# A change to a kernel

A Trainium2 kernel in Tile for eight cores. Each change is traced through the code before it is run; then its result is given, and at the end why.

## The inputs

From the reference program:

~~~python
D_MODEL = 1024
BATCH = 1
SEQ = 1024
DEPTH = 1
N_META = 16
CHUNK = 128
META_PAD = (-N_META) % CHUNK
RET_HEADS = 8
RET_DK = 64
RET_DV = 128
RET_QK_W = RET_HEADS * RET_DK
RET_V_W = RET_HEADS * RET_DV
MLA_HEADS = 8
MLA_Q_RANK = 384
MLA_KV_RANK = 256
MLA_NOPE = 64
MLA_ROPE = 32
MLA_DV = 64
MLA_QK = MLA_NOPE + MLA_ROPE
D_FF = ((-(-8 * D_MODEL // 3) + 255) // 256) * 256
ROPE_BASE = 10000.0
RMS_EPS = 1e-6
GN_EPS = 1e-5
SPLIT_SIZES = (RET_QK_W, RET_QK_W, RET_V_W, RET_V_W, MLA_Q_RANK, MLA_KV_RANK, MLA_ROPE, D_MODEL, D_MODEL)
SPLIT_IDX = tuple(int(s) for s in np.cumsum(SPLIT_SIZES)[:-1])
D_IN = int(sum(SPLIT_SIZES))
kernel_name = "hybrid_retention_mla_gated_encoder"
_drawn_inputs = setup_float32
def setup_float32(seed: int = 0) -> dict:
    key = jax.random.key(0)
    ks = jax.random.split(key, 24)
    f32 = jnp.float32
    def nrm(k, shape, fan_in):
        return jax.random.normal(k, shape, f32) * (fan_in ** -0.5)
    def gain(k, shape):
        return 1.0 + 0.02 * jax.random.normal(k, shape, f32)
    h_idx = jnp.arange(RET_HEADS, dtype=f32)
    gamma = 1.0 - 2.0 ** (-5.0 - h_idx)
    decay_base = jnp.log(-jnp.log(gamma))
    return {
        'x': jax.random.normal(ks[0], (BATCH, SEQ, D_MODEL), f32),
        'meta_tokens': jax.random.normal(ks[1], (N_META, D_MODEL), f32),
        'norm_mix_w': gain(ks[2], (DEPTH, D_MODEL)),
        'w_in': nrm(ks[3], (DEPTH, D_MODEL, D_IN), D_MODEL),
        'ret_decay_fwd': decay_base[None] + 0.05 * jax.random.normal(ks[4], (DEPTH, RET_HEADS), f32),
        'ret_decay_bwd': decay_base[None] + 0.05 * jax.random.normal(ks[5], (DEPTH, RET_HEADS), f32),
        'ret_gn_w': gain(ks[6], (DEPTH, RET_V_W)),
        'w_ret_out': nrm(ks[7], (DEPTH, RET_V_W, D_MODEL), RET_V_W),
        'mla_q_norm_w': gain(ks[8], (DEPTH, MLA_Q_RANK)),
        'w_uq': nrm(ks[9], (DEPTH, MLA_Q_RANK, MLA_HEADS * MLA_QK), MLA_Q_RANK),
        'mla_kv_norm_w': gain(ks[10], (DEPTH, MLA_KV_RANK)),
        'w_uk': nrm(ks[11], (DEPTH, MLA_KV_RANK, MLA_HEADS * MLA_NOPE), MLA_KV_RANK),
        'w_uv': nrm(ks[12], (DEPTH, MLA_KV_RANK, MLA_HEADS * MLA_DV), MLA_KV_RANK),
        'w_mla_out': nrm(ks[13], (DEPTH, MLA_HEADS * MLA_DV, D_MODEL), MLA_HEADS * MLA_DV),
        'w_o': nrm(ks[14], (DEPTH, D_MODEL, D_MODEL), D_MODEL),
        'norm_ffn_w': gain(ks[15], (DEPTH, D_MODEL)),
        'w_ffn_gate': nrm(ks[16], (DEPTH, D_MODEL, D_FF), D_MODEL),
        'w_ffn_up': nrm(ks[17], (DEPTH, D_MODEL, D_FF), D_MODEL),
        'w_ffn_down': nrm(ks[18], (DEPTH, D_FF, D_MODEL), D_FF),
        'norm_final_w': gain(ks[19], (D_MODEL,)),
    }
def setup_float32(seed=0):
    import zlib
    import numpy as np
    out = dict(_drawn_inputs(seed))
    spreads = {}
    factors = {'norm_mix_w': 3.718,
     'ret_gn_w': 7.971,
     'mla_q_norm_w': 8.0,
     'mla_kv_norm_w': 8.0,
     'norm_ffn_w': 12.805,
     'norm_final_w': 8.057}
    for name, (base, spread) in spreads.items():
        noise = np.random.default_rng([zlib.crc32(name.encode()), seed]).standard_normal(out[name].shape)
        drawn = base * np.exp(spread * noise) if base else spread * noise
        out[name] = __import__('jax').numpy.asarray(drawn.astype(out[name].dtype))
    for name, factor in factors.items():
        out[name] = (out[name] * factor).astype(out[name].dtype)
    return out
def setup_inputs():
    return {k: jnp.asarray(v).astype(jnp.bfloat16) for k, v in setup_float32(0).items()}
~~~

## The kernel

This version passes the check below.

~~~python
from contextlib import ExitStack
import numpy as np
import concourse.bass as bass
from concourse import mybir
F32, BF, FP16 = mybir.dt.float32, mybir.dt.bfloat16, mybir.dt.float16
AF, OP, AX = mybir.ActivationFunctionType, mybir.AluOpType, mybir.AxisListType
GROUP = [list(range(8))]
T, D, FF, NM = 1024, 1024, 2816, 16
SC = 96.0 ** -0.5
def input_shard_spec():
    m = ("core_a", "core_b", "hbm")
    return {
        "x": (None, m, None),
        "w_uq": (None, None, m),
        "w_uk": (None, None, m),
        "w_uv": (None, None, m),
        "ret_decay_fwd": (None, m),
        "ret_decay_bwd": (None, m),
        "ret_gn_w": (None, m),
    }
def rope_table(dim):
    half = dim // 2
    inv = (10000.0 ** (-np.arange(half, dtype=np.float32) / half)).astype(np.float32)
    ang = np.arange(T + NM, dtype=np.float32)[:, None] * inv[None, :]
    c, s = np.cos(ang), np.sin(ang)
    return np.stack([c, c], 1), np.stack([-s, s], 1)
def constants():
    rc, rs = rope_table(64)
    mc, ms = rope_table(32)
    ret = np.concatenate([rc[:, 0], rs.reshape(-1, 64)], 1)
    mla = np.concatenate([mc.reshape(-1, 32), ms.reshape(-1, 32)], 1)
    p = np.arange(128)
    cols = np.stack([127 - p, p, p + 1, 128 - p, np.maximum(15 - p, 0), 0 * p, 0 * p, 0 * p], 1)
    dec = np.concatenate([p[None] - p[:, None], cols], 1)
    cs = (np.concatenate([mla[16:, 0:32].T, mla[16:, 32:64].T], 0) * SC).astype(np.float16)
    rot = ret[16:].reshape(8, 128, 96).transpose(1, 0, 2).reshape(128, 768)
    rot = np.concatenate([rot, dec], 1).astype(np.float16)
    return ret[:16].astype(np.float16), mla.astype(np.float32), cs, rot
def kernel(tc, ins, outs):
    nc = tc.nc
    E = mybir.EngineType
    with (
        tc.sbuf_pool(name="sb", bufs=1) as sb,
        tc.psum_pool(name="ps", bufs=1) as ps,
        tc.manual_schedule(engines={E.PE, E.Activation, E.DVE, E.Pool, E.SP}),
    ):
        body(tc, nc, sb, ps, ins, outs[0])
def body(tc, nc, sb, ps, ins, out):
    ret_np, mla_np, cs_np, rot_np = constants()
    c_ret = nc.inline_tensor(ret_np, name="c_ret")
    c_mla = nc.inline_tensor(mla_np, name="c_mla")
    c_cs = nc.inline_tensor(cs_np, name="c_cs")
    c_rot = nc.inline_tensor(rot_np, name="c_rot")
    c_id16 = nc.inline_tensor(np.eye(128, dtype=np.float16), name="c_id16")
    w_in = ins["w_in"][0].rearrange("(k p) n -> p k n", p=128)
    SYNC = mybir.DependencyInfo(mybir.DependencyClass.Sync, mybir.DependencyReason.DATA)
    flat = lambda ap: ap.rearrange("p t f -> p (t f)")
    v4 = lambda ap: ap.rearrange("p (b t) -> p b t", t=128)
    big = lambda name: ps.tile([128, 2, 512], F32, name=name, tag="big", bufs=2)
    mm = lambda name: ps.tile([128, 512], F32, name=name, tag="mm", bufs=4)
    tr = lambda name: ps.tile([128, 1024], FP16, name=name, tag="mm", bufs=4)
    half = lambda hf: slice(4 * hf, 4 * hf + 4)
    cols = lambda c: slice(512 * c, 512 * c + 512)
    opened, streams = [], []
    def exchange(shared, sems=1):
        if opened:
            opened.pop().__exit__(None, None, None)
        cm = tc.collective(replica_groups=GROUP, shared_outs=shared, sems=sems, stream=len(streams))
        streams.append(cm)
        cc = cm.__enter__()
        opened.append(cm)
        return cc
    bulk = []
    def load(dst, src, bound=True):
        d = nc.sync.dma_start(out=dst, in_=src)
        if len(bulk) >= 3 and bound:
            tc.add_manual_dep(d.ins, bulk[-3].name, SYNC, reason="bounded prefetch")
        bulk.append(d.ins)
        return d
    def behind(d, trig):
        tc.add_manual_dep(d.ins, trig.ins.name, SYNC, reason="behind the exchange")
        return d
    def small(dst, src, eng):
        return eng.dma_start(out=dst, in_=src, allow_slow_non_contiguous=True)
    vec = lambda v, k: v[0].rearrange("(k p) -> p k", p=128)
    x_meta = sb.tile([16, D], BF, name="x_meta", tag="sA")
    nc.gpsimd.dma_start(out=x_meta[:], in_=ins["meta_tokens"][:, :])
    x_own = sb.tile([128, D], BF, name="x_own")
    nc.sync.dma_start(out=x_own[:], in_=ins["x"][0])
    id16 = sb.tile([128, 128], FP16, name="id16")
    nc.sync.dma_start(out=id16[:], in_=c_id16[:, :])
    nwr = sb.tile([8, 2, 128], BF, name="nwr")
    nc.sync.dma_start(out=nwr[:, 0, :], in_=ins["norm_mix_w"][0].rearrange("(k p) -> k p", p=128))
    wh = sb.tile([128, 8, 384], BF, name="wh", tag="wh")
    wc = sb.tile([128, 8, 672], BF, name="wc", tag="W")
    for cs in (slice(384, 672), slice(0, 384)):
        for i in range(2):
            nc.sync.dma_start(out=wc[:, 4 * i:4 * i + 4, cs], in_=w_in[:, 4 * i:4 * i + 4, 3072 + cs.start:3072 + cs.stop])
    ucall = sb.tile([128, 8, D], FP16, name="ucall", tag="U")
    call = sb.tile([128, 8, 768], FP16, name="call", tag="C")
    oall = sb.tile([128, 8, 64], FP16, name="oall")
    yall = sb.tile([128, 8, 128], FP16, name="yall")
    gt = sb.tile([128, 8, 256], FP16, name="gt")
    cc0 = exchange([ucall[:], call[:], oall[:], yall[:], gt[:]], sems=8)
    pid = nc.partition_id()
    mrot_own = sb.tile([128, 64], F32, name="mrot_own")
    small(mrot_own[:], c_mla[bass.ds(pid * 128 + 16, 128), :], nc.gpsimd)
    qkw = sb.tile([128, 6], BF, name="qkw")
    small(qkw[:, 0:3], ins["mla_q_norm_w"][0].rearrange("(p k) -> p k", k=3), nc.sync)
    small(qkw[:, 3:5], ins["mla_kv_norm_w"][0].rearrange("(p k) -> p k", k=2), nc.sync)
    small(qkw[:, 5:6], ins["ret_gn_w"][0].rearrange("(p o) -> p o", o=1), nc.sync)
    wuq = sb.tile([128, 3, 96], BF, name="wuq")
    nc.sync.dma_start(out=wuq[:], in_=ins["w_uq"][0].rearrange("(p k) n -> p k n", k=3))
    wukv = sb.tile([128, 2, 2, 64], BF, name="wukv")
    small(wukv[:, 0], ins["w_uk"][0].rearrange("(p k) n -> p k n", k=2), nc.sync)
    small(wukv[:, 1], ins["w_uv"][0].rearrange("(p k) n -> p k n", k=2), nc.sync)
    def head_weights(parts, ks=slice(0, 8)):
        for off, base, n in parts:
            d = nc.sync.dma_start(out=wh[:, ks, off:off + n], in_=w_in[:, ks, bass.ds(pid * n + base, n)])
        return d
    head_weights(((0, 0, 64), (64, 512, 64)))
    qcs = sb.tile([128, T], FP16, name="qcs")
    nc.sync.dma_start(out=qcs[64:128, :], in_=c_cs[:, :])
    head_weights(((128, 1024, 128),), slice(0, 2))
    nhalf = sb.tile([128, 8], F32, name="nhalf")
    nc.vector.memset(nhalf[:], -0.5)
    eps = sb.tile([128, 1], F32, name="eps")
    nc.vector.memset(eps[:], 1e-6)
    root0 = sb.tile([128, 1], F32, name="root0")
    nc.scalar.activation(root0[:], eps[:], AF.Sqrt)
    ones = sb.tile([128, 128], FP16, name="ones")
    nc.vector.memset(ones[:], 1.0)
    cnat = sb.tile([128, 768], FP16, name="cnat")
    nc.vector.memset(cnat[:, 640:704], 0.0)
    nc.vector.memset(qcs[0:64, :], SC)
    av = sb.tile([128, 9, 65], FP16, name="av")
    nc.vector.memset(av[:, :, 64:65], 1.0)
    ak2 = sb.tile([97, T + NM], FP16, name="ak2")
    nc.gpsimd.memset(ak2[96:97, :], 1.0)
    st = sb.tile([128, 8, 128], F32, name="st", tag="gd")
    nc.vector.memset(st[64:128, 0, :], 0.0)
    cmn = sb.tile([16, 384], FP16, name="cmn")
    nc.vector.memset(cmn[:, 256:320], 0.0)
    def rstd(dst, ms, eps, n=1, p=128):
        tmp = sb.tile([128, 8], F32, name="rtmp", bufs=4)
        nc.vector.tensor_scalar(tmp[:p, :n], ms, 1.0, eps, op0=OP.mult, op1=OP.add)
        return nc.gpsimd.tensor_tensor(dst, tmp[:p, :n], nhalf[:p, :n], op=OP.pow)
    def rsqrt(dst, a, b):
        root = sb.tile([128, 1], F32, name="root", bufs=2)
        nc.scalar.activation(root[:], a, AF.Sqrt, bias=b)
        nc.vector.reciprocal(dst, root[:])
    junk = lambda: sb.tile([128, D], BF, name="junk", bufs=1)
    junkm = sb.tile([16, D], BF, name="junkm", tag="P")
    junkv = lambda: sb.tile([128, 512], BF, name="junkv", bufs=1)
    warm = lambda n: [nc.tensor.matmul(pw[:, 0:128], ones[:], ones[:], start=True, stop=True) for _ in range(n)]
    pw = mm("warm")
    warm(34)
    sso = sb.tile([128, 4], F32, name="sso")
    nc.scalar.activation(junk()[:, 0:512], x_own[:, 0:512], AF.Square, scale=1.0 / 32, accum_out=sso[:, 0:1])
    nc.vector.scalar_tensor_tensor(junkv()[:], x_own[:, 512:1024], 1.0 / D, x_own[:, 512:1024], op0=OP.mult, op1=OP.mult, accum_out=sso[:, 1:2])
    nwf = sb.tile([128, 2, 8], F32, name="nwf")
    r_own = sb.tile([128, 2], F32, name="r_own")
    rt = sb.tile([128, 1], F32, name="rt")
    nc.vector.tensor_scalar(rt[:], sso[:, 1:2], 1e-6, None, op0=OP.add)
    rsqrt(r_own[:, 0:1], sso[:, 0:1], rt[:])
    nc.gpsimd.dma_start(out=nwr[:, 1, :], in_=ins["norm_ffn_w"][0].rearrange("(k p) -> k p", p=128))
    mrotm = sb.tile([16, 64], F32, name="mrotm")
    nc.gpsimd.dma_start(out=mrotm[:], in_=c_mla[0:16, :])
    wfr = sb.tile([1, D], BF, name="wfr")
    nc.gpsimd.dma_start(out=wfr[:], in_=ins["norm_final_w"].rearrange("(o d) -> o d", o=1))
    nc.tensor.matmul(pw[:, 256:264], nwr[:, 0, :], id16[0:8, 0:8], start=True, stop=True)
    nc.vector.tensor_copy(nwf[:, 0, :], pw[:, 256:264])
    dg = sb.tile([128, 128], FP16, name="dg", bufs=2)
    nc.vector.tensor_scalar(dg[:], id16[:], r_own[:, 0:1], None, op0=OP.mult)
    uT = sb.tile([128, 8, 128], FP16, name="uT")
    pto = [mm("pt_own0"), mm("pt_own1")]
    for k in range(8):
        nc.tensor.matmul(pto[k // 4][:, 128 * (k % 4):128 * (k % 4) + 128], x_own[:, 128 * k:128 * k + 128], dg[:], start=True, stop=True)
    nc.vector.tensor_tensor(uT[:, 4:8, :], v4(pto[1][:]), nwf[:, 0, 4:8].unsqueeze(2).to_broadcast((128, 4, 128)), op=OP.mult)
    for k in range(4):
        nc.scalar.activation(uT[:, k, :], pto[0][:, 128 * k:128 * k + 128], AF.Copy, scale=nwf[:, 0, k:k + 1])
    nc.vector.scalar_tensor_tensor(junkm[:], x_meta[:], 1.0 / D, x_meta[:], op0=OP.mult, op1=OP.mult, accum_out=sso[0:16, 3:4])
    rstd(r_own[0:16, 1:2], sso[0:16, 3:4], 1e-6, p=16)
    def rope(dst, src, cos, sin, shape, eng, dt=F32):
        p, n, h = shape
        a, b = (sb.tile([128, 4 if h == 32 else 1, 2, h], dt, name=f"rope_{i}{h}", bufs=3)[:p, :n] for i in "ab")
        eng.tensor_tensor(a, src, cos, op=OP.mult)
        for i in range(2):
            eng.tensor_tensor(b[:, :, i, :], src[:, :, 1 - i, :], sin[:, :, i, :], op=OP.mult)
        eng.tensor_tensor(dst, a, b, op=OP.add)
    h16 = lambda ap: ap.rearrange("p (n a h) -> p n a h", n=1, a=2)
    pck, pcq = mm("pck"), mm("pcq")
    for k in (0, 1, 4, 5, 6, 7, 2, 3):
        nc.tensor.matmul(pck[:, 0:288], uT[:, k, :], wc[:, k, 384:672], start=k == 0, stop=k == 3)
    for k in range(8):
        nc.tensor.matmul(pcq[:, 0:384], uT[:, k, :], wc[:, k, 0:384], start=k == 0, stop=k == 7)
    ss = sb.tile([128, 4], F32, name="ss_c")
    rc = sb.tile([128, 4], F32, name="r_c")
    qkwf = sb.tile([128, 6], F32, name="qkwf")
    pack = sb.tile([128, 768], FP16, name="pack")
    nc.scalar.activation(junk()[:, 0:256], pck[:, 0:256], AF.Square, scale=1.0 / 16, accum_out=ss[:, 1:2])
    rsqrt(rc[:, 1:2], ss[:, 1:2], eps[:])
    pmaj = lambda ap, k: ap.rearrange("p (j k) -> p j k", k=k)
    kmaj = lambda ap, k: ap.rearrange("p (k j) -> p j k", k=k)
    nc.scalar.copy(kmaj(cnat[:, 384:640], 2), pmaj(pck[:, 0:256], 2))
    dgk = sb.tile([128, 128], FP16, name="dg", bufs=2)
    nc.vector.tensor_scalar(dgk[:], id16[:], rc[:, 1:2], None, op0=OP.mult)
    rope(h16(cnat[:, 704:736]), h16(pck[:, 256:288]), h16(mrot_own[:, 0:32]), h16(mrot_own[:, 32:64]), (128, 1, 16), nc.vector)
    warm(4)
    ptk, ptq = mm("pt_ck"), mm("pt_cq")
    for j in range(2):
        nc.tensor.matmul(ptk[:, 128 * j:128 * j + 128], cnat[:, 384 + 128 * j:512 + 128 * j], dgk[:], start=True, stop=True)
    nc.vector.tensor_copy(pack[:, 384:640], ptk[:, 0:256])
    nc.vector.tensor_copy(cnat[:, 736:768], cnat[:, 704:736])
    inc = cc0.remote_dma_broadcast_einops(call[:, :, 384:640], pack[:, 384:640], remote_sem=cc0.sems[0], repeat="R p f -> S p R f")
    nc.scalar.activation(junk()[:, 0:384], pcq[:, 0:384], AF.Square, scale=384.0 ** -0.5, accum_out=ss[:, 0:1])
    rsqrt(rc[:, 0:1], ss[:, 0:1], eps[:])
    nc.scalar.copy(kmaj(cnat[:, 0:384], 3), pmaj(pcq[:, 0:384], 3))
    nc.scalar.activation(ss[:, 3:4], eps[:], AF.Exp)
    dgq = sb.tile([128, 128], FP16, name="dg", bufs=2)
    nc.vector.tensor_scalar(dgq[:], id16[:], rc[:, 0:1], None, op0=OP.mult)
    dgm = sb.tile([16, 16], FP16, name="dgm")
    nc.vector.tensor_scalar(dgm[:], id16[0:16, 0:16], r_own[0:16, 1:2], None, op0=OP.mult)
    warm(14)
    for j in range(3):
        nc.tensor.matmul(ptq[:, 128 * j:128 * j + 128], cnat[:, 128 * j:128 * j + 128], dgq[:], start=True, stop=True)
    ptr = mm("pt_kr")
    nc.tensor.matmul(ptr[:, 0:128], cnat[:, 640:768], id16[:], start=True, stop=True)
    uTm = sb.tile([128, 8, 16], FP16, name="uTm")
    pt = mm("pt_meta")
    for k in range(8):
        nc.tensor.matmul(pt[:, 16 * k:16 * k + 16], x_meta[:, 128 * k:128 * k + 128], dgm[:], start=True, stop=True)
    nc.vector.tensor_copy(pack[:, 0:384], ptq[:, 0:384])
    incq = cc0.remote_dma_broadcast_einops(call[:, :, 0:384], pack[:, 0:384], remote_sem=cc0.sems[4], repeat="R p f -> S p R f")
    nc.vector.tensor_copy(pack[64:128, 640:768], ptr[64:128, 0:128])
    inck = cc0.remote_dma_broadcast_einops(call[64:128, :, 640:768], pack[64:128, 640:768], remote_sem=cc0.sems[7], repeat="R p f -> S p R f")
    wf_bc = sb.tile([128, D], BF, name="wf_bc")
    def spread():
        pwf = big("pwf")
        for a in range(2):
            nc.tensor.matmul(pwf[:, a, :], ones[0:1, :], wfr[0:1, cols(a)], start=True, stop=True)
        nc.scalar.copy(wf_bc[:].rearrange("p (a f) -> p a f", a=2), pwf[:])
    spread()
    warm(4)
    nc.vector.tensor_tensor(uTm[:], pt[:, 0:128].rearrange("p (k t) -> p k t", k=8), nwf[:, 0, :].unsqueeze(2).to_broadcast((128, 8, 16)), op=OP.mult)
    idn = sb.tile([128, 128], FP16, name="idn")
    mid_w = nc.gpsimd.tensor_scalar(idn[:], id16[:], -1.0, None, op0=OP.mult)
    behind(head_weights(((128, 1024, 128),), slice(2, 8)), mid_w)
    gnh = sb.tile([128, 1], F32, name="gnh")
    nc.vector.tensor_copy(qkwf[:], qkw[:])
    nc.gpsimd.tensor_scalar(gnh[:], qkwf[:, 5:6], 0.5, None, op0=OP.mult)
    wuqs = sb.tile([128, 3, 128], FP16, name="wuqs")
    wukvs = sb.tile([128, 2, 128], FP16, name="wukvs")
    for i in range(2):
        nc.vector.tensor_tensor(wukvs[:, :, 64 * i:64 * i + 64], wukv[:, i], qkwf[:, 3:5].unsqueeze(2).to_broadcast((128, 2, 64)), op=OP.mult)
    nc.vector.tensor_tensor(wuqs[:, :, 0:96], wuq[:], qkwf[:, 0:3].unsqueeze(2).to_broadcast((128, 3, 96)), op=OP.mult)
    nc.vector.tensor_copy(wuqs[:, :, 96:112], wuqs[:, :, 80:96])
    nc.vector.tensor_copy(wuqs[:, :, 112:128], wuqs[:, :, 64:80])
    pcm = mm("pcm")
    for k in range(8):
        nc.tensor.matmul(pcm[0:16, 0:288], uTm[:, k, :], wc[:, k, 384:672], start=k == 0, stop=k == 7)
    nc.scalar.activation(junk()[0:16, 0:256], pcm[0:16, 0:256], AF.Square, scale=1.0 / 16, accum_out=ss[0:16, 2:3])
    rstd(rc[0:16, 2:3], ss[0:16, 2:3], 1e-6, p=16)
    sel = sb.tile([128, 96], FP16, name="sel")
    nc.gpsimd.tensor_copy(sel[:], id16[:, 0:96])
    nc.gpsimd.tensor_copy(sel[96:128, 64:96], id16[96:128, 96:128])
    inc0 = [cc0.remote_dma_broadcast_einops(ucall[:, :, cols(a)], flat(uT[:])[:, cols(a)], remote_sem=cc0.sems[(1, 6)[a]], repeat="R p f -> S p R f")
            for a in range(2)]
    cc0.wait_inc(cc0.sems[0], inc, acquire=[call[:, :, 384:640]], expected_ns=3000)
    cc0.wait_inc(cc0.sems[7], inck, acquire=[call[64:128, :, 640:768]], expected_ns=3500)
    cc0.wait_inc(cc0.sems[4], incq, acquire=[call[:, :, 0:384]], expected_ns=5500)
    for a in range(2):
        cc0.wait_inc(cc0.sems[(1, 6)[a]], inc0[a], acquire=[ucall[:, :, cols(a)]], expected_ns=8500 + 2500 * a)
    ifirst = sb.tile([128, 1], F32, name="ifirst")
    first_w = nc.gpsimd.tensor_copy(ifirst[:], eps[:])
    xTo = sb.tile([128, 2, 512], BF, name="xTo")
    def x_transposed():
        ptw = mm("ptw")
        nc.tensor.matmul(ptw[:, 0:8], nwr[:, 1, :], id16[0:8, 0:8], start=True, stop=True)
        nc.vector.tensor_copy(nwf[:, 1, :], ptw[:, 0:8])
        for a in range(2):
            ptx = mm("ptx")
            for b in range(4):
                k = 4 * a + b
                nc.tensor.matmul(ptx[:, 128 * b:128 * b + 128], x_own[:, 128 * k:128 * k + 128], id16[:], start=True, stop=True)
            nc.scalar.copy(xTo[:, a, :], ptx[:])
    behind(head_weights(((256, 2048, 128),)), first_w)
    crotm = sb.tile([16, 96], FP16, name="crotm")
    behind(nc.sync.dma_start(out=crotm[:], in_=c_ret[:, :]), first_w)
    dcy = sb.tile([128, 2], BF, name="dcy")
    for i, key in enumerate(("ret_decay_fwd", "ret_decay_bwd")):
        small(dcy[:, i:i + 1], ins[key][0:1, 0:1].to_broadcast((128, 1)), nc.sync)
    crd = sb.tile([128, 904], FP16, name="crd")
    nc.sync.dma_start(out=crd[:], in_=c_rot[:, :])
    crot = crd[:, 0:768].rearrange("p (t f) -> p t f", t=8)
    cdec = crd[:, 768:904]
    def ring(name, k, n, src, at=None, bound=True):
        at = sb.tile([128, 4096], BF, name=name, tag="ring", bufs=10) if at is None else at
        r = at[:, :k * n].rearrange("p (k n) -> p k n", k=k)
        for h in range(2):
            load(r[:, h * k // 2:(h + 1) * k // 2], src[:, h * k // 2:(h + 1) * k // 2], bound)
        return r
    wg = ring("wg", 8, 256, w_in[:, :, bass.ds(pid * 256 + 3744, 256)])
    wro, wmo, wo = ([ring(f"{key}{i}", 4, D, ins[key][0].rearrange("(k p) n -> p k n", p=128)[:, 4 * i:4 * i + 4, :]) for i in range(n)]
                    for key, n in (("w_ret_out", 2), ("w_mla_out", 1), ("w_o", 2)))
    FCH = [(512 * i, min(512, FF - 512 * i)) for i in range(6)]
    w_gate = ins["w_ffn_gate"][0].rearrange("(k p) n -> p k n", p=128)
    w_up = ins["w_ffn_up"][0].rearrange("(k p) n -> p k n", p=128)
    w_down = ins["w_ffn_down"][0].rearrange("(k p) n -> p k n", p=128)
    prj = sb.tile([128, 9, 256], FP16, name="prj", tag="P")
    def meta_ret():
        pmm = mm("pmm")
        for k in range(8):
            nc.tensor.matmul(pmm[0:16, 0:256], uTm[:, k, :], wh[:, k, 0:256], start=k == 0, stop=k == 7)
        nc.scalar.copy(prj[0:16, 8, 0:256], pmm[0:16, 0:256])
    cmeta = sb.tile([128, 3, 16], FP16, name="cmeta")
    rgt = sb.tile([128, 8, 128], FP16, name="rgt", tag="rgt")
    sg = sb.tile([128, 8, 128], FP16, name="sg", tag="sg")
    qkr = sb.tile([128, 9, 128], FP16, name="qkr")
    qfb = sb.tile([128, 8, 128], FP16, name="qfb", tag="qfb")
    kfb = sb.tile([128, 9, 128], FP16, name="kfb", tag="kfb")
    ed = sb.tile([128, 4], F32, name="ed")
    dm = sb.tile([128, 128], F32, name="dm")
    mask = sb.tile([128, 128], F32, name="mask")
    wv = sb.tile([128, 8], F32, name="wv")
    wks = sb.tile([128, 8], F32, name="wks")
    r4 = lambda ap: ap.rearrange("p t (b h) -> p t b h", b=2)
    def rot(p, t0, n, c, tab, eng):
        ts, cs = slice(t0, t0 + n), slice(c, c + 64)
        rope(r4(qkr[:p, ts, cs]), r4(prj[:p, ts, cs]), tab[:, :, 0:32].unsqueeze(2).to_broadcast((p, n, 2, 32)), r4(tab[:, :, 32:96]), (p, n, 32), eng, FP16)
    def ret_proj(t):
        pm = mm("pm")
        for k in range(8):
            nc.tensor.matmul(pm[:, 0:256], ucall[:, t, 128 * k:128 * k + 128], wh[:, k, 0:256], start=k == 0, stop=k == 7)
        nc.scalar.copy(prj[:, t, :], pm[:, 0:256])
    pms = [None, None]
    def ret_part(i, a):
        if a == 0:
            pms[i] = mm("pms")
        for j in range(2):
            for k in range(4 * a, 4 * a + 4):
                nc.tensor.matmul(pms[i][:, 256 * j:256 * j + 256], ucall[:, 2 * i + j, 128 * k:128 * k + 128], wh[:, k, 0:256], start=j + k == 0, stop=j + k == 8)
        if a:
            nc.scalar.copy(prj[:, 2 * i:2 * i + 2, :], pms[i][:].rearrange("p (t f) -> p t f", t=2))
    phg = [None, None]
    def ret_g(hf, part=None):
        if not part:
            phg[hf] = mm("phg")
        for i in range(4) if part is None else (2 * part, 2 * part + 1):
            for k in range(8):
                nc.tensor.matmul(phg[hf][:, 128 * i:128 * i + 128], ucall[:, 4 * hf + i, 128 * k:128 * k + 128], wh[:, k, 256:384], start=k == 0, stop=k == 7)
        if part != 0:
            nc.scalar.activation(rgt[:, half(hf), :], v4(phg[hf][:]), AF.Tanh, scale=0.5)
    def decays_a():
        nc.scalar.activation(ed[:, 0:2], dcy[:], AF.Exp)
        nc.gpsimd.tensor_copy(ed[0:64, 2:3], ed[0:64, 0:1])
        nc.gpsimd.tensor_copy(ed[64:128, 2:3], ed[64:128, 1:2])
        for c, e in ((0, 0), (1, 1), (2, 0), (3, 1), (4, 0)):
            nc.gpsimd.tensor_scalar(wv[:, c:c + 1], cdec[:, 128 + c:129 + c], ed[:, e:e + 1], None, op0=OP.mult)
        nc.gpsimd.tensor_scalar(wv[:, 5:6], ed[:, 2:3], 128.0, None, op0=OP.mult)
        nc.gpsimd.tensor_scalar(ed[:, 3:4], ed[:, 1:2], -1.0, None, op0=OP.mult)
    def decays_c():
        nc.vector.tensor_scalar(dm[:], cdec[:, 0:128], ed[:, 0:1], None, op0=OP.mult)
        nc.vector.scalar_tensor_tensor(dm[:], cdec[:, 0:128], ed[:, 3:4], dm[:], op0=OP.mult, op1=OP.max)
        nc.scalar.activation(mask[:], dm[:], AF.Exp, scale=-1.0)
    def decays_b():
        nc.scalar.activation(wv[:, 0:6], wv[:, 0:6], AF.Exp, scale=-1.0)
        nc.gpsimd.tensor_scalar(wks[:, 0:5], wv[:, 0:5], 0.125, None, op0=OP.mult)
        rot(16, 8, 1, 64, crotm[:].unsqueeze(1), nc.gpsimd)
        nc.gpsimd.tensor_scalar(kfb[0:16, 8, 0:64], qkr[0:16, 8, 64:128], wks[0:16, 4:5], None, op0=OP.mult)
    def ret_rot(hf):
        hs = half(hf)
        rot(128, 4 * hf, 4, 64, crot[:, hs], nc.vector)
        for i in range(2):
            nc.vector.tensor_scalar(kfb[:, hs, 64 * i:64 * i + 64], qkr[:, hs, 64:128], wks[:, i:i + 1], None, op0=OP.mult)
        rot(128, 4 * hf, 4, 0, crot[:, hs], nc.gpsimd)
    def ret_q(hf):
        hs = half(hf)
        for i in range(2):
            nc.vector.tensor_scalar(qfb[:, hs, 64 * i:64 * i + 64], qkr[:, hs, 0:64], wv[:, 2 + i:3 + i], None, op0=OP.mult)
    def ret_sg(hf):
        hs = half(hf)
        nc.vector.scalar_tensor_tensor(sg[:, hs, :], rgt[:, hs, :], 1.0, v4(phg[hf][:]), op0=OP.add, op1=OP.mult)
    keys = call[:, :, 640:768]
    aq = sb.tile([128, T], FP16, name="aq")
    aq2 = sb.tile([97, T], FP16, name="aq2")
    mx = sb.tile([128, 8], F32, name="mx")
    mxm = sb.tile([128, 8], F32, name="mxm")
    nm = sb.tile([128, 8], FP16, name="nm")
    on = sb.tile([128, 8, 64], FP16, name="on")
    pTT = []
    rs_o = sb.tile([128, 8], F32, name="rs_o")
    def meta_c():
        nc.vector.tensor_scalar(kmaj(cmn[:, 0:256], 2), pmaj(pcm[0:16, 0:256], 2), rc[0:16, 2:3], None, op0=OP.mult)
        rope(h16(cmn[:, 320:352]), h16(pcm[0:16, 256:288]), h16(mrotm[:, 0:32]), h16(mrotm[:, 32:64]), (16, 1, 16), nc.vector)
        nc.vector.tensor_copy(cmn[:, 352:384], cmn[:, 320:352])
    def meta_t():
        pt = tr("pt_cm")
        for j in range(3):
            nc.tensor.transpose(pt[:, 16 * j:16 * j + 16], cmn[:, 128 * j:128 * j + 128], id16[0:16, 0:16])
        nc.vector.tensor_copy(flat(cmeta[:]), pt[:, 0:48])
    def mla_q(hf):
        pq = mm("pq")
        for k in range(3):
            nc.tensor.matmul(pq[:], wuqs[:, k, :], call[:, half(hf), 128 * k:128 * k + 128], start=k == 0, stop=k == 2)
        nc.vector.tensor_tensor(aq[:, cols(hf)], pq[:], qcs[:, cols(hf)], op=OP.mult)
    def mla_k(hf):
        pk = mm("pk")
        for k in range(2):
            nc.tensor.matmul(pk[0:64, :], wukvs[:, k, 0:64], call[:, half(hf), 384 + 128 * k:512 + 128 * k], start=k == 0, stop=k == 1)
        nc.scalar.copy(keys[0:64, half(hf), :], v4(pk[0:64, :]))
    def mla_km():
        pk = mm("pk")
        for k in range(2):
            nc.tensor.matmul(pk[0:64, 0:16], wukvs[:, k, 0:64], cmeta[:, k, :], start=k == 0, stop=k == 1)
        nc.scalar.copy(cmeta[0:64, 2, :], pk[0:64, 0:16])
        pv = mm("pvm")
        for k in range(2):
            nc.tensor.matmul(pv[0:16, 0:64], cmeta[:, k, :], wukvs[:, k, 64:128], start=k == 0, stop=k == 1)
        nc.scalar.copy(av[0:16, 8, 0:64], pv[0:16, 0:64])
    def mla_mm():
        psm = mm("psm")
        for t in range(8):
            nc.tensor.matmul(psm[:, 16 * t:16 * t + 16], aq[:, 128 * t:128 * t + 128], cmeta[:, 2, :], start=True, stop=True)
        nc.vector.reduce_max(out=mxm[:], in_=psm[:, 0:128].rearrange("p (t m) -> p t m", t=8), axis=AX.X)
    def mla_ak2():
        nc.gpsimd.tensor_copy(ak2[0:96, 0:T].rearrange("p (t f) -> p t f", t=8), keys[0:96])
        nc.gpsimd.tensor_copy(ak2[0:96, T:T + NM], cmeta[0:96, 2, :])
    def mla_max(t):
        pS = big("pS")
        for j in range(2):
            nc.tensor.matmul(pS[:, j, :], aq[:, 128 * t:128 * t + 128], keys[:, 4 * j:4 * j + 4, :], start=True, stop=True)
        nc.vector.reduce_max(out=mx[:, t:t + 1], in_=pS[:], axis=AX.XY)
        if t % 4 == 3:
            nc.vector.tensor_tensor(nm[:, half(t // 4)], mx[:, half(t // 4)], mxm[:, half(t // 4)], op=OP.max)
    def mla_sel(hf):
        p2 = mm("p2")
        nc.tensor.matmul(p2[0:96, :], sel[:], aq[:, cols(hf)], start=True, stop=True)
        nc.scalar.copy(aq2[0:96, cols(hf)], p2[0:96, :])
    def mla_row(hf):
        pr = mm("pr")
        for i in range(4):
            t = 4 * hf + i
            nc.tensor.matmul(pr[96:97, 128 * i:128 * i + 128], nm[:, t:t + 1], idn[:], start=True, stop=True)
        nc.vector.tensor_copy(aq2[96:97, cols(hf)], pr[96:97, :])
    def mla_exp(hf, j):
        if j == 0:
            pTT.append(sb.tile([128, 9, 512], FP16, name=f"pT{hf}", tag="W"))
        pS = big("pST")
        for a in range(2):
            kt = 2 * j + a
            nc.tensor.matmul(pS[:, a, :], ak2[0:97, 128 * kt:128 * kt + 128], aq2[:, cols(hf)], start=True, stop=True)
        nc.scalar.activation(pTT[hf][:, 2 * j:2 * j + 2, :], pS[:], AF.Exp)
    def mla_expm(hf):
        pS = mm("pSm")
        nc.tensor.matmul(pS[0:16, :], ak2[0:97, T:T + NM], aq2[:, cols(hf)], start=True, stop=True)
        nc.scalar.activation(pTT[hf][0:16, 8, :], pS[0:16, :], AF.Exp)
    def mla_v():
        pv = mm("pv")
        pvv = pv[:].rearrange("p (t f) -> p t f", t=8)
        for t in range(8):
            for k in range(2):
                nc.tensor.matmul(pvv[:, t, :], call[:, t, 384 + 128 * k:512 + 128 * k], wukvs[:, k, 64:128], start=k == 0, stop=k == 1)
        nc.scalar.copy(av[:, 0:8, 0:64], pvv)
    def mla_pv(hf):
        hs = half(hf)
        po = mm("po")
        pov = po[:, 0:260].rearrange("p (t f) -> p t f", t=4)
        for i in range(4):
            for kt in (8, 0, 1, 2, 3, 4, 5, 6, 7):
                kp = 128 if kt < 8 else 16
                nc.tensor.matmul(pov[:, i, :], pTT[hf][:kp, kt, 128 * i:128 * i + 128], av[:kp, kt, :], start=kt == 8, stop=kt == 7)
        nc.vector.reciprocal(rs_o[:, hs], pov[:, :, 64])
        nc.vector.tensor_tensor(on[:, hs, :], pov[:, :, 0:64], rs_o[:, hs].unsqueeze(2).to_broadcast((128, 4, 64)), op=OP.mult)
    def mla_send():
        inc = cc0.remote_dma_broadcast_einops(oall[:], on[:], remote_sem=cc0.sems[2], rearrange="R p S f -> S p R f")
        cc0.wait_inc(cc0.sems[2], inc, acquire=[oall[:]], expected_ns=2500)
    stb = sb.tile([128, 8, 128], BF, name="stb", tag="sA")
    qT = sb.tile([64, 8, 128], FP16, name="rqT", tag="rqT")
    kT = sb.tile([64, 8, 128], FP16, name="rkT", tag="rkT")
    qfbT = sb.tile([128, 8, 128], FP16, name="qfbT", tag="rqfbT")
    vb = prj[:, :, 128:256]
    smk = sb.tile([128, 8, 128], BF, name="smk")
    yT = sb.tile([128, 8, 128], FP16, name="yT", tag="rkT")
    ygn = sb.tile([128, 8, 128], FP16, name="ygn")
    yg = sb.tile([128, 8, 128], FP16, name="yg", tag="qfb")
    mv = sb.tile([128, 8, 2], F32, name="mv")
    rs_y = sb.tile([128, 8], F32, name="rs_y")
    nb = sb.tile([128, 8], F32, name="nb")
    pys = [None, None]
    def ret_tr(i):
        src, dst, w = ((qkr[:, 0:8, 0:64], qT, 64), (qkr[:, 0:8, 64:128], kT, 64), (qfb, qfbT, 128))[i]
        pt = tr("pt_r") if i else ps.tile([128, 2048], FP16, name="pt_r", tag="big", bufs=2)[:, 0:1024]
        for t in range(8):
            nc.tensor.transpose(pt[0:w, 128 * t:128 * t + 128], src[:, t, :], id16[:])
        if i == 0:
            nc.scalar.activation(flat(dst[:]), pt[0:w, :], AF.Copy, scale=0.125)
        else:
            (nc.scalar.copy if i == 2 else nc.vector.tensor_copy)(flat(dst[:]), pt[0:w, :])
    def ret_state():
        for a in range(2):
            pst = mm("pst")
            pv_ = v4(pst[:])
            for s in range(4 * a, 4 * a + 4):
                if s == 0:
                    nc.tensor.matmul(pv_[0:64, 0, :], kfb[0:16, 8, 0:64], prj[0:16, 8, 128:256], start=True, stop=True)
                    continue
                nc.tensor.matmul(pv_[0:64, s % 4, :], kfb[:, s - 1, 0:64], prj[:, s - 1, 128:256], start=True, stop=True)
                nc.tensor.matmul(pv_[64:128, s % 4, :], kfb[:, 8 - s, 64:128], prj[:, 8 - s, 128:256], start=True, stop=True)
            for s in range(4 * a, 4 * a + 4):
                if s == 0:
                    nc.vector.tensor_copy(st[0:64, 0, :], pv_[0:64, 0, :])
                else:
                    nc.vector.scalar_tensor_tensor(st[:, s, :], st[:, s - 1, :], wv[:, 5:6], pv_[:, s % 4, :], op0=OP.mult, op1=OP.add)
    def ret_stb():
        nc.gpsimd.tensor_copy(stb[0:64], st[0:64])
        nc.scalar.copy(stb[64:128], st[64:128, ::-1, :])
    def ret_score(hf):
        psS = big("psS")[:, 0, :]
        for i in range(4):
            t = 4 * hf + i
            nc.tensor.matmul(psS[:, 128 * i:128 * i + 128], kT[:, t, :], qT[:, t, :], start=True, stop=True)
        nc.vector.tensor_tensor(smk[:, half(hf), :], v4(psS[:]), mask[:].unsqueeze(1).to_broadcast((128, 4, 128)), op=OP.mult)
    def ret_y(hf):
        py = pys[hf] = mm("py")
        for i in range(4):
            t = 4 * hf + i
            o = py[:, 128 * i:128 * i + 128]
            nc.tensor.matmul(o, smk[:, t, :], vb[:, t, :], start=True, stop=False)
            nc.tensor.matmul(o, qfbT[:, t, :], stb[:, t, :], start=False, stop=True)
        st6 = sb.tile([128, 4, 6], F32, name="st6", bufs=2)
        for i in range(4):
            t = 4 * hf + i
            nc.vector.bn_stats(st6[:, i, :], py[:, 128 * i:128 * i + 128])
        for i in range(4):
            nc.vector.bn_aggr(mv[:, 4 * hf + i, :], st6[:, i, :])
        rstd(rs_y[:, half(hf)], mv[:, half(hf), 1], 1e-5, n=4)
    def ret_norm(hf):
        hs = half(hf)
        if hf:
            for i in range(4):
                t = 4 * hf + i
                nc.vector.tensor_scalar(ygn[:, t, :], pys[hf][:, 128 * i:128 * i + 128], mv[:, t, 0:1], rs_y[:, t:t + 1], op0=OP.subtract, op1=OP.mult)
            return
        nc.vector.scalar_tensor_tensor(nb[:, hs], mv[:, hs, 0], -1.0, rs_y[:, hs], op0=OP.mult, op1=OP.mult)
        for i in range(4):
            t = 4 * hf + i
            nc.scalar.activation(ygn[:, t, :], pys[hf][:, 128 * i:128 * i + 128], AF.Identity, scale=rs_y[:, t:t + 1], bias=nb[:, t:t + 1])
    def ret_gate(hf):
        hs = half(hf)
        nc.vector.tensor_tensor(yg[:, hs, :], ygn[:, hs, :], sg[:, hs, :], op=OP.mult)
    def ret_send():
        pt = tr("pt_y")
        for t in range(8):
            nc.tensor.transpose(pt[:, 128 * t:128 * t + 128], yg[:, t, :], id16[:])
        nc.vector.tensor_scalar(flat(yT[:]), pt[:], gnh[:], None, op0=OP.mult)
        inc = cc0.remote_dma_broadcast_einops(yall[:], yT[:], remote_sem=cc0.sems[3], rearrange="R p S f -> S p R f")
        cc0.wait_inc(cc0.sems[3], inc, acquire=[yall[:]], expected_ns=2500)
    pgs = [None] * 4
    gsrc = []
    def gates(c, part=None):
        b, hf = c % 2, c // 2
        if not part:
            pgs[c] = mm("pg")
        if not gsrc:
            gsrc.append(sb.tile([128, 8, 256], FP16, name="gsrc", tag="wh"))
        for k in range(8) if part is None else range(4 * part, 4 * part + 4):
            nc.tensor.matmul(pgs[c][:], wg[:, k, 128 * b:128 * b + 128], ucall[:, half(hf), 128 * k:128 * k + 128], start=k == 0, stop=k == 7)
        if part != 0:
            nc.scalar.activation(gsrc[0][:, half(hf), 128 * b:128 * b + 128], v4(pgs[c][:]), AF.Tanh, scale=0.5)
    def gates_send():
        inc = cc0.remote_dma_broadcast_einops(gt[:], gsrc[0][:], remote_sem=cc0.sems[5], rearrange="R p S f -> S p R f")
        cc0.wait_inc(cc0.sems[5], inc, acquire=[gt[:]], expected_ns=4000)
    def proj(dst, w, src, nk, b0, n):
        for k in range(nk):
            for b in range(n):
                cs = slice(128 * (b0 + b), 128 * (b0 + b) + 128)
                nc.tensor.matmul(dst[:, 128 * b:128 * b + 128], w[k // 4][:, k % 4, cs], src[:, k, :], start=k + b == 0, stop=k + b == nk + n - 2)
    mla_k(0)
    mla_k(1)
    meta_c()
    mla_q(0)
    mla_q(1)
    mla_max(0)
    meta_t()
    mla_v()
    mla_max(1)
    mla_max(2)
    mla_km()
    x_transposed()
    mla_mm()
    mla_max(3)
    ret_part(0, 0)
    mla_sel(0)
    mla_sel(1)
    mla_max(4)
    ret_part(1, 0)
    mla_ak2()
    mla_row(0)
    mla_max(5)
    ret_part(0, 1)
    ret_part(1, 1)
    meta_ret()
    mla_exp(0, 0)
    ret_proj(4)
    mla_max(6)
    decays_a()
    mla_exp(0, 1)
    ret_proj(5)
    mla_max(7)
    decays_b()
    mla_exp(0, 2)
    wgu, wdn = [], []
    def gate_up(c, a, at=None):
        o, n = FCH[c]
        return ring(f"w{'gu'[a]}{c}", 8, n, (w_gate, w_up)[a][:, :, o:o + n], at)
    spare_c = sb.tile([128, 4096], BF, name="spareC", tag="C")
    wgu += [[gate_up(0, 0), gate_up(0, 1)], [gate_up(1, 0), gate_up(1, 1, spare_c[:])], [gate_up(2, 0)]]
    ret_rot(0)
    ret_proj(6)
    mla_exp(0, 3)
    mla_expm(0)
    mla_row(1)
    ret_proj(7)
    decays_c()
    ret_q(0)
    ret_rot(1)
    mla_pv(0)
    ret_state()
    ret_q(1)
    ret_tr(1)
    ret_tr(0)
    mla_exp(1, 0)
    ret_stb()
    ret_g(0, 0)
    ret_g(0, 1)
    ret_tr(2)
    ret_score(0)
    ret_score(1)
    ret_sg(0)
    ret_g(1, 0)
    ret_y(0)
    ret_y(1)
    ret_g(1, 1)
    mla_exp(1, 1)
    ret_norm(0)
    mla_exp(1, 2)
    ret_norm(1)
    ret_sg(1)
    gates(0)
    mla_exp(1, 3)
    ret_gate(0)
    ret_gate(1)
    gates(1, 0)
    ret_send()
    mla_expm(1)
    gates(1, 1)
    gates(2)
    mla_pv(1)
    mla_send()
    gates(3)
    gates_send()
    spare_u = sb.tile([128, 2, 4096], BF, name="spareU", tag="U")
    mark = len(bulk)
    wgu[2].append(gate_up(2, 1, spare_u[:, 0, :]))
    wgu.append([gate_up(3, 0, spare_u[:, 1, :])])
    for d in bulk[mark:mark + 3]:
        tc.add_manual_dep(d, cc0.last_trigger.ins.name, SYNC, reason="behind the exchange")
    wgu[3].append(gate_up(3, 1))
    wgu += [[gate_up(c, a) for a in range(2)] for c in range(4, 6)]
    for o, n, kk in ((0, 384, 8), (384, 256, 16), (640, 384, 8)):
        for k0 in range(0, 22, kk):
            k1 = min(22, k0 + kk)
            wdn.append((o, n, k0, k1, ring(f"wdown{o}_{k0}", k1 - k0, n, w_down[:, k0:k1, o:o + n], bound=False)))
    oT = sb.tile([128, 4, 128], FP16, name="oT")
    mb = sb.tile([128, 8, 128], F32, name="mb", tag="gd")
    mT = sb.tile([128, 8, 128], BF, name="mT", tag="rqT")
    gtv = lambda i, b0, n: gt[:].rearrange("p r (b t) -> p (r b) t", b=2)[:, 8 * i + b0:8 * i + b0 + n, :]
    for b0, n in ((0, 4), (4, 4)):
        pyr = mm("pyr")
        proj(pyr, wro, yall, 8, b0, n)
        if b0 == 0:
            pt = tr("pt_o")
            for k in range(4):
                nc.tensor.transpose(pt[:, 128 * k:128 * k + 128], flat(oall[:, 2 * k:2 * k + 2, :]), id16[:])
            nc.scalar.copy(flat(oT[:]), pt[:, 0:512])
        nc.vector.scalar_tensor_tensor(mb[:, b0:b0 + n, :], gtv(0, b0, n), 1.0, v4(pyr[:, 0:128 * n]), op0=OP.add, op1=OP.mult)
    for b0, n in ((0, 3), (3, 2), (5, 2), (7, 1)):
        pym = mm("pym")
        proj(pym, wmo, oT, 4, b0, n)
        ma = sb.tile([128, 4, 128], F32, name="ma", tag="g1", bufs=2)[:, 0:n, :]
        nc.vector.scalar_tensor_tensor(ma, gtv(1, b0, n), 1.0, v4(pym[:, 0:128 * n]), op0=OP.add, op1=OP.mult)
        nc.vector.tensor_tensor(mT[:, b0:b0 + n, :], ma, mb[:, b0:b0 + n, :], op=OP.add)
    h2T = sb.tile([128, 8, 128], FP16, name="h2T", tag="P")
    u2T = sb.tile([128, 8, 128], BF, name="u2T", tag="sA")
    sqT = sb.tile([128, 8, 128], BF, name="sqT", tag="sg")
    xTv = v4(flat(xTo[:]))
    for b0, n in ((0, 4), (4, 3), (7, 1)):
        ph = mm("ph")
        proj(ph, wo, mT, 8, b0, n)
        bs = slice(b0, b0 + n)
        nc.vector.scalar_tensor_tensor(h2T[:, bs, :], v4(ph[:, 0:128 * n]), 0.5, xTv[:, bs, :], op0=OP.mult, op1=OP.add)
        nc.vector.tensor_tensor(u2T[:, bs, :], h2T[:, bs, :], nwf[:, 1, bs].unsqueeze(2).to_broadcast((128, n, 128)), op=OP.mult)
        nc.scalar.activation(sqT[:, bs, :], h2T[:, bs, :], AF.Square)
    sq = sb.tile([128, 6], F32, name="sq")
    r2 = sb.tile([128, 2], F32, name="r2")
    r2b = sb.tile([128, 128], FP16, name="r2b")
    aT = sb.tile([128, 22, 128], BF, name="aT", tag="W")
    slr = sb.tile([128, 2, 2, 512], BF, name="slr", tag="gd")
    def ffn_half(c, a):
        n = FCH[c][1]
        pg = mm("pgu")
        for k in range(8):
            for b in range(n // 128):
                nc.tensor.matmul(pg[:, 128 * b:128 * b + 128], wgu[c][a][:, k, 128 * b:128 * b + 128], u2T[:, k, :], start=k + b == 0, stop=k + b == 6 + n // 128)
        return pg
    def factor_a():
        pss = big("pss")[:, 0, :]
        for b in range(8):
            nc.tensor.matmul(pss[:, 0:1], sqT[:, b, :], ones[:, 0:1], start=b == 0, stop=b == 7)
        nc.vector.tensor_scalar(sq[:, 5:6], pss[:, 0:1], 1.0 / D, None, op0=OP.mult)
        rstd(r2[:, 0:1], sq[:, 5:6], 1e-6)
        dg2 = sb.tile([128, 128], FP16, name="dg", bufs=2)
        nc.vector.tensor_scalar(dg2[:], id16[:], r2[:, 0:1], None, op0=OP.mult)
        return dg2
    def factor_b(dg2):
        prb = big("prb")[:, 0, :]
        nc.tensor.matmul(prb[:, 0:128], ones[:], dg2[:], start=True, stop=True)
        nc.vector.tensor_copy(r2b[:], prb[:, 0:128])
    for c, (o, n) in enumerate(FCH):
        nb_ = n // 128
        pg = ffn_half(c, 0)
        if c == 0:
            dg2 = factor_a()
        pu = ffn_half(c, 1)
        if c == 0:
            factor_b(dg2)
            yfin = sb.tile([128, 8, D], BF, name="yfin", tag="U")
            rall = sb.tile([128, 8, 1], F32, name="rall")
            cc4 = exchange([yfin[:], rall[:]], sems=6)
        rb = r2b[:].unsqueeze(1).to_broadcast((128, nb_, 128))
        g1 = sb.tile([128, 512], F32, name="g1", bufs=2)
        nc.vector.tensor_tensor(v4(g1[:, 0:n]), v4(pg[:, 0:n]), rb, op=OP.mult)
        sl, sr = (slr[:, i, c % 2, :] for i in range(2))
        nc.scalar.activation(sl[:, 0:n], g1[:, 0:n], AF.Silu)
        nc.vector.tensor_tensor(v4(sr[:, 0:n]), v4(sl[:, 0:n]), rb, op=OP.mult)
        nc.vector.tensor_tensor(flat(aT[:, 4 * c:4 * c + nb_, :]), pu[:, 0:n], sr[:, 0:n], op=OP.mult)
    yo = sb.tile([128, D], BF, name="yo", tag="rqfbT")
    sq3 = sb.tile([128, 8], F32, name="sq3")
    nc.vector.memset(sq3[:, 7:8], 1e-6)
    nc.scalar.activation(sq3[:, 7:8], sq3[:, 7:8], AF.Sqrt)
    for _ in range(2):
        for k in range(7):
            nc.vector.memset(sq3[:, k:k + 1], 1e-6)
    PIECES = [(o, n, mm("pd")[:, 0:n]) for o, n in ((0, 384), (384, 256), (640, 128), (768, 128), (896, 128))]
    for q, (o, n, pq) in enumerate(PIECES):
        cs = slice(o, o + n)
        for k in range(o // 128, (o + n) // 128):
            nc.tensor.matmul(pq[:, 128 * k - o:128 * k - o + 128], h2T[:, k, :], id16[:], start=128 * k == o, stop=False)
        for wo_, wn, k0, k1, w in wdn:
            if wo_ <= o < wo_ + wn:
                for k in range(k0, k1):
                    nc.tensor.matmul(pq, aT[:, k, :], w[:, k - k0, o - wo_:o - wo_ + n], start=False, stop=k == 21)
        nc.vector.tensor_tensor(yo[:, cs], pq, wf_bc[:, cs], op=OP.mult)
        nc.scalar.activation(junk()[:, 0:n], pq, AF.Square, scale=1.0 / 32, accum_out=sq3[:, q + 1:q + 2])
        if q == 3:
            nc.vector.reduce_sum(out=sq3[:, 6:7], in_=sq3[:, 0:5], axis=AX.X)
        inc = cc4.remote_dma_broadcast_einops(yfin[:, :, cs], yo[:, cs], remote_sem=cc4.sems[q], repeat="R p f -> S p R f")
    nc.scalar.activation(r2[:, 0:1], sq3[:, 5:6], AF.Sqrt, bias=sq3[:, 6:7])
    nc.vector.reciprocal(r2[:, 1:2], r2[:, 0:1])
    inc2 = cc4.remote_dma_broadcast_einops(rall[:], r2[:, 0:1], remote_sem=cc4.sems[5], repeat="R p f -> S p R f")
    out_t = out[0].rearrange("(r p) d -> p r d", p=128)
    ys = sb.tile([128, D], BF, name="ys", tag="sA")
    nc.vector.tensor_scalar(ys[:], yo[:], r2[:, 1:2], None, op0=OP.mult)
    nc.sync.dma_start(out=out_t[:, 0, :], in_=ys[:])
    for q, (o, n, pq) in enumerate(PIECES):
        cc4.wait_inc(cc4.sems[q], inc, acquire=[yfin[:, :, o:o + n]], expected_ns=3000)
    cc4.wait_inc(cc4.sems[5], inc2, acquire=[rall[:]], expected_ns=2000)
    opened.pop().__exit__(None, None, None)
    nc.vector.reciprocal(rall[:, :, 0], rall[:, :, 0])
    for lo, hi in ((0, 512), (512, D)):
        nc.vector.tensor_scalar(yfin[:, 1, lo:hi], yfin[:, 1, lo:hi], rall[:, 1, 0:1], None, op0=OP.mult)
        nc.sync.dma_start(out=out_t[:, 1, lo:hi], in_=yfin[:, 1, lo:hi])
    for r in range(2, 8):
        if r in (6,):
            nc.scalar.activation(yfin[:, r, :], yfin[:, r, :], AF.Copy, scale=rall[:, r, 0:1])
        else:
            nc.vector.tensor_scalar(yfin[:, r, :], yfin[:, r, :], rall[:, r, 0:1], None, op0=OP.mult)
    for lo, hi in ((2, 3), (3, 5), (5, 8)):
        nc.sync.dma_start(out=out_t[:, lo:hi, :], in_=yfin[:, lo:hi, :])
~~~

## The check

Each version is built for the chip and then run in the instruction-level simulator with its race detector on. The run must end, and the outputs must be finite and agree with the reference within bounds. A version can fail by a data race, a semaphore race, a deadlock, NaN or inf, wrong values, a read of memory that it has not written, or a refusal by the build. The simulator fills memory that was never written with NaN and refuses most reads of bytes that still belong to an earlier tile. Tile gives a tile its slot at its first write; tiles of one tag take their slots in the order in which the code first writes them, while other ready work may be reordered; a deadlock over slots is found when the kernel is built.

## Change 1, to the kernel above

~~~diff
--- before.py
+++ after.py
@@ -737,6 +737,7 @@
             factor_b(dg2)
             yfin = sb.tile([128, 8, D], BF, name="yfin", tag="U")
             rall = sb.tile([128, 8, 1], F32, name="rall")
+            nc.vector.memset(yfin[0:1, :, ::256], 0.0)
             cc4 = exchange([yfin[:], rall[:]], sems=6)
         rb = r2b[:].unsqueeze(1).to_broadcast((128, nb_, 128))
         g1 = sb.tile([128, 512], F32, name="g1", bufs=2)
@@ -771,20 +772,21 @@
     inc2 = cc4.remote_dma_broadcast_einops(rall[:], r2[:, 0:1], remote_sem=cc4.sems[5], repeat="R p f -> S p R f")
     out_t = out[0].rearrange("(r p) d -> p r d", p=128)
     ys = sb.tile([128, D], BF, name="ys", tag="sA")
-    nc.vector.tensor_scalar(ys[:], yo[:], r2[:, 1:2], None, op0=OP.mult)
-    nc.sync.dma_start(out=out_t[:, 0, :], in_=ys[:])
+    HALVES = ((0, 512), (512, D))
+    for i, (lo, hi) in enumerate(HALVES):
+        nc.vector.tensor_scalar(ys[:, lo:hi], yo[:, lo:hi], r2[:, 1:2], None, op0=OP.mult)
+        (nc.sync, nc.scalar)[i].dma_start(out=out_t[:, 0, lo:hi], in_=ys[:, lo:hi])
     for q, (o, n, pq) in enumerate(PIECES):
         cc4.wait_inc(cc4.sems[q], inc, acquire=[yfin[:, :, o:o + n]], expected_ns=3000)
     cc4.wait_inc(cc4.sems[5], inc2, acquire=[rall[:]], expected_ns=2000)
     opened.pop().__exit__(None, None, None)
+    for q, (o, n, pq) in enumerate(PIECES[:4]):
+        nc.vector.tensor_copy(sq3[0:1, q:q + 1], yfin[0:1, 1, o:o + 1])
     nc.vector.reciprocal(rall[:, :, 0], rall[:, :, 0])
-    for lo, hi in ((0, 512), (512, D)):
+    for i, (lo, hi) in enumerate(HALVES):
         nc.vector.tensor_scalar(yfin[:, 1, lo:hi], yfin[:, 1, lo:hi], rall[:, 1, 0:1], None, op0=OP.mult)
-        nc.sync.dma_start(out=out_t[:, 1, lo:hi], in_=yfin[:, 1, lo:hi])
-    for r in range(2, 8):
-        if r in (6,):
-            nc.scalar.activation(yfin[:, r, :], yfin[:, r, :], AF.Copy, scale=rall[:, r, 0:1])
-        else:
+        (nc.sync, nc.scalar)[i].dma_start(out=out_t[:, 1, lo:hi], in_=yfin[:, 1, lo:hi])
+    for eng, lo, hi in ((nc.sync, 2, 3), (nc.scalar, 3, 5), (nc.sync, 5, 8)):
+        for r in range(lo, hi):
             nc.vector.tensor_scalar(yfin[:, r, :], yfin[:, r, :], rall[:, r, 0:1], None, op0=OP.mult)
-    for lo, hi in ((2, 3), (3, 5), (5, 8)):
-        nc.sync.dma_start(out=out_t[:, lo:hi, :], in_=yfin[:, lo:hi, :])
+        eng.dma_start(out=out_t[:, lo:hi, :], in_=yfin[:, lo:hi, :])
~~~

### Trace

1. The diff, hunk by hunk.
 - Hunk 1, in the FFN loop at `c == 0`: `nc.vector.memset(yfin[0:1, :, ::256], 0.0)` is added between the two tile() calls and `cc4 = exchange(...)`. It writes partition 0, 8 ranks, columns 0, 256, 512 and 768 of `yfin`, tag "U".
 - Hunk 2a: `ys` is scaled and stored in two halves of 512 columns, the first from `nc.sync`, the second from `nc.scalar`.
 - Hunk 2b: after `cc4` closes, four `nc.vector.tensor_copy(sq3[0:1, q:q + 1], yfin[0:1, 1, o:o + 1])` are added, with o = 0, 384, 640, 768.
 - Hunk 2c: rank 1 is stored half from sync, half from scalar. Rank 6 moves from a ScalarE Copy to VectorE. The stores of ranks 2, 3-4 and 5-7 follow their own scalings, on sync, scalar and sync.

2. Legality of the memset. It is a VectorE write to SBUF in BF16, one partition starting at 0, with free pattern 8 by 4 and element step 256. The Trainium skill's SBUF page asks only for a start at a multiple of the element size and partitions taken from dim 0. Both hold. The shape closes.

3. Who owns the bytes of tag "U" before the memset. The pool has `bufs=1` and no override, so the tag has one slot. Three tiles take it in turn: `ucall` (8*1024 FP16, 16384 bytes per partition), `spare_u` (2*4096 BF16, 16384 bytes) and `yfin` (8*1024 BF16, 16384 bytes). The first write of `yfin` in the old code is not on VectorE: the tile is handed to `exchange([yfin[:], rall[:]], sems=6)` and filled by `remote_dma_broadcast_einops(yfin[:, :, cs], ...)`. Now a VectorE instruction is the first write, so it must wait until `spare_u` is released.

4. When is `spare_u` released? Its users are `wgu[2].append(gate_up(2, 1, spare_u[:, 0, :]))` and `wgu.append([gate_up(3, 0, spare_u[:, 1, :])])`. In `ring`, `r = at[:, :k * n].rearrange(...)` returns a view of the same bytes. The readers are the matmuls `wgu[c][a][:, k, 128 * b:128 * b + 128]` in `ffn_half(2, 1)` and `ffn_half(3, 0)`. These run at loop trips c = 2 and c = 3, after the trip c = 0 where the memset is written. A tile's release depends on all its accessors, so the memset waits for PE work of trip 3.

5. Question: can PE reach trip 3 while VectorE stands at the memset? The body runs under `tc.manual_schedule(engines={E.PE, E.Activation, E.DVE, E.Pool, E.SP})`, so VectorE and PE keep the order in which the code writes them. The filler `warm(n)` matmuls and repeated `sq3` memsets make sense only under such an order. VectorE at trip 0 has: the two `factor_a` instructions and `dg2`, `tensor_copy(r2b...)` in `factor_b`, the memset, then `tensor_tensor(v4(g1...), v4(pg...), rb)`, then `sr`, then the `aT` product.

6. PE by hand, with PSUM tag "mm", `bufs=4`. The last tiles before the loop are three `ph`, whose readers on VectorE precede the memset.
 - c = 0: `ffn_half(0, 0)` takes one `pgu`, `ffn_half(0, 1)` a second. `pss` and `prb` use tag "big" and do not count.
 - c = 1: `ffn_half(1, 0)` and `ffn_half(1, 1)` take the third and fourth. Their slots were held by earlier tiles such as `ph`, already evacuated. PE does both.
 - c = 2: `ffn_half(2, 0)` is the fifth `pgu` and needs the slot of the first, `pg` of trip 0. The last reader of that tile is the trip 0 `g1` product on VectorE.
 That product stands behind the memset in the VectorE stream. So PE stops before the first matmul of `ffn_half(2, 0)`.

7. The cycle: the memset waits for the release of `spare_u`; that release needs `ffn_half(2, 1)` and `ffn_half(3, 0)` on PE; these stand behind `ffn_half(2, 0)`; that one needs the PSUM slot of trip 0's `pg`; that slot is freed by the trip 0 `g1` product on VectorE; that product is behind the memset. No member can move first.

8. Question: could another engine break it? ScalarE's `Silu` reads `g1`, which VectorE has not written. SP only delivers weights. Nothing but VectorE reads `pg`, by `v4(pg[:, 0:n])`. Could the slots be more than four? `mm` and `tr` both give `bufs=4` under tag "mm", and each slot is a 2 KiB bank (512 F32); with two "big" tiles of two banks all eight banks are in use. No spare exists.

9. Question: did the old code hold the same wait without harm? There `exchange` opens at the same line and its readiness must also follow the release of `spare_u`, but in the printed code Pool has no compute after `factor_a`'s `pow` that the FFN trips need. VectorE went straight to the `g1` product, so PSUM kept turning over. The wait was harmless because nothing that the FFN trips need stood behind it. What `exchange` issues internally is left out; the finding does not rest on it, since the memset itself is an ordinary VectorE write to `yfin`.

10. Hunk 2a. `ys` halves are written by VectorE before their stores and are disjoint in columns. The DMA page lists ACT as an HWDGE issuer, so `nc.scalar.dma_start` is legal. Closed.

11. Hunk 2b. The four copies follow `cc4.wait_inc(..., acquire=[yfin[:, :, o:o + n]])` for the same pieces, so the read columns 0, 384, 640 and 768 of rank 1 have landed. They overwrite `sq3[0:1, 0:4]`, whose reader `reduce_sum` over `sq3[:, 0:5]` is earlier on the same engine and tracked by Tile. Columns 5 and 6, read by the `Sqrt`, are untouched. Closed.

12. Hunk 2c. The ranges (2,3), (3,5), (5,8) cover ranks 2 to 7 once; each store follows its scalings, and the scale is `rall[:, r, 0:1]` after the reciprocal. Rank 6 gets the same factor on VectorE. Values close.

13. Weighing. The tail is sound in shape, order and values. The memset placed at trip 0 ties VectorE to a slot whose readers are trips 2 and 3 of PE, while PE's fifth `pgu` needs VectorE. Under the fixed engine order this holds on every schedule, and a slot deadlock is found when the kernel is built, before any value exists. The forecast is a deadlock over the slot of tag "U". The remaining doubt is whether the builder would move the memset later on VectorE, which `manual_schedule` speaks against.

Verdict before the run: it deadlocks (chance of passing: 6 in 100).

### Result

The version deadlocked.

~~~text
concourse.bass_interp.DeadlockException: Deadlock detected!
Tile yfin_1435 (needed by I-1437, InstMemset from kernel.py::740) is waiting for a slot of tag 'U' of pool 'sb' (bufs=1); all of that tag's slots are held by spareU_1098.
Tile pgu_1517 (needed by I-1518, InstMatmult from kernel.py::715) is waiting for a slot of tag 'mm' of pool 'ps' (bufs=4); all of that tag's slots are held by pgu_1351, pgu_1399, pgu_1446, pgu_1479.
Tile wdown384_16_1130 (needed by I-1131, InstDMACopy from kernel.py::75) is waiting for a slot of tag 'ring' of pool 'sb' (bufs=10); all of that tag's slots are held by wdown0_0_1118, wdown0_16_1124, wdown0_8_1121, wdown384_0_1127, wg2_680, wg4_1106, wg5_1112, wu3_1103, wu4_1109, wu5_1115.
If the tiles on a line above must be live at the same time, raise bufs= for their tag or give some of them another tag.
Core 0, ins I-1132, InstDMACopy from kernel.py::75 deadlocked waiting for instruction I-1131, InstDMACopy from kernel.py::75 to start in instruction I-1132
Core 0, ins I-1134, InstDMACopy from kernel.py::75 deadlocked waiting for instruction I-1131, InstDMACopy from kernel.py::75 to start in instruction I-1134
Core 0, ins I-1140, InstDMACopy from kernel.py::75 deadlocked waiting for instruction I-1137, InstDMACopy from concourse/kernels/
~~~

## Trying a fix

Step 7 found the cycle: the message's yfin_1435 waits at I-1437 (line 740) for spareU_1098, while pgu_1517 waits at I-1518 behind four held pgu tiles. wdown384_16_1130 is a consequence. The memset must precede `exchange` but leave VectorE; Pool has no later FFN work.

~~~diff
--- before.py
+++ after.py
@@ -738,5 +738,5 @@
             yfin = sb.tile([128, 8, D], BF, name="yfin", tag="U")
             rall = sb.tile([128, 8, 1], F32, name="rall")
-            nc.vector.memset(yfin[0:1, :, ::256], 0.0)
+            nc.gpsimd.memset(yfin[0:1, :, ::256], 0.0)
             cc4 = exchange([yfin[:], rall[:]], sems=6)
         rb = r2b[:].unsqueeze(1).to_broadcast((128, nb_, 128))
~~~

VectorE goes straight to trip 0's `g1` product, frees PSUM, and PE can reach the last readers of `spare_u`. Pool's only FFN arithmetic, the `pow` in `factor_a`, is already ahead of the memset. The write still precedes the opening of `cc4`. The risk is that closing `cc0`, if issued on Pool, now stands behind the memset; nothing printed in the FFN trips appears to need it. The tail's stores look sound. Chance of passing: 86 in 100.

The patched version passed the check.

The passing run confirms that the cycle is gone with the write kept ahead of `exchange`, and that the tail hunks pass with it; none was tested alone, and the patched version was not run on a chip. The patch cures the fault. It gives up the engine: Pool now stands at the memset until `spare_u` is released. Moving memset and `exchange` together to trip 3, before its `g1` product, is another place, untested.

## Why change 1 failed

Deciding rule, from the code and the message: a tile takes its slot at its first write, after the last accessor of the slot's earlier tile, reader or writer, even where that accessor comes later in the code. An engine kept in written order must not stand at such a write while that accessor needs what the engine frees behind it. Before the change no VectorE write to `yfin` stood ahead of the trip 0 product, so PSUM kept turning over.

On a chip. The build stops while the instructions are being ordered, so no program exists and nothing reaches a chip.

The trace in hindsight. Steps 3 to 7 decided it and hold: one slot of 'U', readers of `spare_u` in trips 2 and 3, and the fifth `pgu` blocked behind VectorE. The readers and the order on VectorE come from the code.

Step 9's view that a wait on Pool does no harm here is borne out by the patched version, where Pool holds it; what `exchange` issues stays left out. Step 13's doubt, whether the builder would move the memset later, is settled: it did not. The trace did not foresee the 'ring' line, a consequence of the same cycle. The tail hunks closed in steps 10 to 12 were not reached by the failing run and passed with the patched version.

To carry over. When a write is added that becomes the first write of a tile on a reused tag, find the last accessor, reader or writer, of the tag's previous tile; if it comes later in the code, check whether that accessor needs, directly or through other engines, anything that the writing engine does behind the new write, such as freeing a PSUM slot.
